# A change to a kernel

A Trainium2 kernel in raw Bass for eight cores. Each change is traced through the code before it is run; then its result is given, and at the end why.

## The inputs

From the reference program:

~~~python
D_MODEL = 1024
BATCH = 16
SEQ = 2048
DEPTH = 2
HEAD_DIM_A = 64
N_HEADS_A = 6
D_A = N_HEADS_A * HEAD_DIM_A
HEAD_DIM_B = 96
N_HEADS_B = 4
D_B = N_HEADS_B * HEAD_DIM_B
POOL_WINDOWS = (2, 4, 8, 16)
N_GROUPS_C = len(POOL_WINDOWS)
GROUP_DIM_C = 64
D_C = N_GROUPS_C * GROUP_DIM_C
D_MIX = D_A + D_B + D_C
D_IN = 2 * D_A + 2 * D_B + D_C
CONV_WIDTH = 31
CHUNK = 128
D_FF = ((8 * D_MODEL // 3 + 255) // 256) * 256
RMS_EPS = 1e-6
LN_EPS = 1e-5
kernel_name = "hybrid_conv_gmlp_pool_block"
def setup_inputs(seed: int = 0) -> dict:
    key = jax.random.key(seed)
    ks = jax.random.split(key, 20)
    n = lambda k, shape, s: jax.random.normal(k, shape, jnp.float32) * s
    L = DEPTH
    return {
        "x": n(ks[0], (BATCH, SEQ, D_MODEL), 1.0),
        "norm1_g": 1.0 + n(ks[1], (L, D_MODEL), 0.02),
        "w_in": n(ks[2], (L, D_MODEL, D_IN), D_MODEL ** -0.5),
        "conv_w": n(ks[3], (L, CONV_WIDTH, D_A), CONV_WIDTH ** -0.5),
        "conv_b": n(ks[4], (L, D_A), 0.01),
        "conv_ln_g": 1.0 + n(ks[5], (L, D_A), 0.02),
        "conv_ln_b": n(ks[6], (L, D_A), 0.01),
        "w_pw": n(ks[7], (L, D_A, D_A), D_A ** -0.5),
        "sg_ln_g": 1.0 + n(ks[8], (L, D_B), 0.02),
        "sg_ln_b": n(ks[9], (L, D_B), 0.01),
        "w_s": n(ks[10], (L, N_HEADS_B, CHUNK, CHUNK), CHUNK ** -0.5),
        "b_s": 1.0 + n(ks[11], (L, N_HEADS_B, CHUNK), 0.02),
        "w_pool": n(ks[12], (L, N_GROUPS_C, GROUP_DIM_C, GROUP_DIM_C), GROUP_DIM_C ** -0.5),
        "pool_scale": 1.0 + n(ks[13], (L, D_C), 0.02),
        "w_out": n(ks[14], (L, D_MIX, D_MODEL), D_MIX ** -0.5),
        "norm2_g": 1.0 + n(ks[15], (L, D_MODEL), 0.02),
        "w_gate_up": n(ks[16], (L, D_MODEL, 2 * D_FF), D_MODEL ** -0.5),
        "w_down": n(ks[17], (L, D_FF, D_MODEL), D_FF ** -0.5),
        "final_g": 1.0 + n(ks[18], (D_MODEL,), 0.02),
    }
~~~

## The kernel

This version passes the check below. Parts that the changes do not touch are left out, as marked.

~~~python
from collections import deque
import numpy as np
import concourse.bass as bass
import concourse.mybir as mybir
from concourse.bass_utils import run_bass_kernel_spmd
F32 = mybir.dt.float32
BF16 = mybir.dt.bfloat16
AF = mybir.ActivationFunctionType
ALU = mybir.AluOpType
D = 1024
S = 2048
NT = 512
NJ = S // NT
DA = 384
DB = 384
# ... lines 16 to 19 left out
ZH = 16
TB = 16
NBLK = S // TB
NI = 8
NG = DA // NI
ND = 3
RMS_EPS = 1e-6
LN_EPS = 1e-5
N_CORES = 8
CHUNKS = [(0, 6), (6, 6), (12, 6), (18, 4)]
NRING = 3
# ... lines 31 to 43 stand in the diff
        self.ops = []
        self.gen = 0
        self.cnt = 0
        self.waited = {}
        self.dma_rr = 0
        self.dma_vals = {}
    @property
    def semkey(self):
        return ("e", self.name, self.gen)
SEM_LIMIT = 30000
N_DMA_SEMS = {"gpsimd": 20, "sync": 24, "scalar": 4}
class Prog:
    def __init__(self):
        self.eng = {n: Eng(n) for n in ("tensor", "vector", "scalar", "gpsimd", "sync")}
# ... lines 58 to 70 stand in the diff
                self.ranged.append(b)
        elif rng is not None:
            assert b.rng == rng, (key, b.rng, rng)
        return b
    def add(self, engname, fn, reads=(), writes=(), dma=False, final=False):
        e = self.eng[engname]
        deps = {}
        def need(tok):
            if tok is None:
                return
            k, v = tok
            if deps.get(k, 0) < v:
                deps[k] = v
        for b in reads:
            need(b.w)
            for o in b.ov:
                need(o.w)
        for b in writes:
            need(b.w)
            for t in b.r.items():
                need(t)
            for o in b.ov:
                need(o.w)
                for t in o.r.items():
                    need(t)
        if dma:
# ... lines 97 to 119 left out
        e.ops.append((fn, waits, tok, dma))
# ... lines 121 to 131 left out
    def emit(self, nc):
        keys = set()
        for e in self.eng.values():
            for fn, waits, tok, dma in e.ops:
# ... lines 136 to 142 left out
        with nc.Block() as block:
            def mk(e):
                def body(eh):
                    for fn, waits, tok, dma in e.ops:
# ... lines 147 to 149 left out
                        ins.then_inc(sems[tok[0]], 16 if dma else 1)
# ... lines 151 to 164 left out
def build_program(nseq=2, depth=2):
    nc = bass.Bass("TRN2", target_bir_lowering=False)
    P = Prog()
    L = depth
    def din(name, shape):
        return nc.dram_tensor(name, list(shape), F32, kind="ExternalInput").ap()
    x_d = din("x", [nseq, S, D])
    w_a_d = din("w_a", [L, 128, 8, 2 * DA])
    w_uv_d = din("w_uv", [L, 128, 8, 2 * DB])
# ... lines 174 to 184 left out
    pv_d = din("pvec", [128, L, NPV])
    final_g_d = din("final_g", [D])
    out_d = nc.dram_tensor("out", [nseq, S, D], F32, kind="ExternalOutput").ap()
    yd = [nc.dram_tensor("yd%d" % i, [S, DA], BF16, kind="Internal").ap() for i in range(2)]
    base = (nc.sbuf_base + 31) // 32 * 32
    top = nc.sbuf_top
    cur = [base]
    B = P.buf
# ... lines 193 to 195 left out
    def alloc(name, shape, dt):
        nb = nbytes(shape, dt)
        off = cur[0]
        cur[0] += nb
        assert cur[0] <= top, (name, cur[0], top)
        return nc.alloc_sbuf_tensor_at(name, list(shape), dt, offset=off)
    identF = alloc("identF", [128, 128], F32)
    identb = alloc("identb", [128, 128], BF16)
    onesb = alloc("onesb", [128, 128], BF16)
    mhalf = alloc("mhalf", [128, 16], F32)
    invcnt = alloc("invcnt", [128, 2, 16], F32)
    invw = alloc("invw", [128, 2], F32)
    M8 = alloc("M8", [128, NI], F32)
    ocS = alloc("ocS", [128, 2], BF16)
    pv = alloc("pv", [128, L, NPV], F32)
    wsT = alloc("wsT", [128, 4, 128], BF16)
    w_pw = alloc("w_pw_sb", [128, 3, DA], BF16)
    wpl = alloc("wpl", [128, 2, 128], BF16)
    dsp = alloc("dsp", [128, 3, 4, 128], BF16)
    sqr = [alloc("sqr%d" % i, [128, NT], BF16) for i in range(2)]
    r1 = alloc("r1", [128, 16], F32)
    r2 = alloc("r2", [128, 16], F32)
    rF = alloc("rF", [128, 16], F32)
    spf = alloc("spf", [128, 8], F32)
# ... lines 220 to 225 stand in the diff
    class AT:
        def __init__(self, name, off, shape, dt):
            self.name = name
            self.off = off
# ... lines 230 to 238 stand in the diff
    w_z = AT("w_z_sb", 12288, [128, 8, DC], BF16)
    w_uv = AT("w_uv_sb", 16384, [128, 8, 2 * DB], BF16)
    wo = AT("wo", 0, [128, 8, D], BF16)
    xb = [AT("xb%d" % j, 28672 + 8192 * j, [128, 8, NT], BF16) for j in range(NJ)]
    h2T = [AT("h2T%d" % j, 28672 + 8192 * j, [128, 8, NT], BF16) for j in range(NJ)]
    ybT = [AT("ybT%d" % j, 28672 + 8192 * j, [128, 3, NT], BF16) for j in range(NJ)]
    yc = [AT("yc%d" % j, 28672 + 8192 * j + 4096, [128, 2, NT], BF16) for j in range(NJ)]
    toep = AT("toep", 61440, [128, NG, ND, NI, TB], BF16)
    xc = AT("xc", 61440, [128, DA, TB], F32)
    ring = [AT("ring%d" % i, 61440 + 8192 * i, [128, 2, 8, 256], BF16) for i in range(NRING)]
    wd = AT("wd", 86016, [128, 6, D], BF16)
# ... lines 250 to 258 stand in the diff
    sig = [AT("sig%d" % i, 116928 + 1536 * i, [128, DA], F32) for i in range(2)]
# ... lines 260 to 266 stand in the diff
    rbc = AT("rbc", 132288, [128, NT], F32)
    cbB = AT("cbB", 132288, [128, DA], F32)
    XSO = [45056, 61440, 77824, 61440]
    xstage = [[AT("xst%d_%d" % (j, q), XSO[j] + 4096 * q, [128, D], F32) for q in range(4)] for j in range(NJ)]
    gFB = AT("gFB", 94208, [128, D], F32)
    osA = [AT("osA%d" % i, 98304 + 4096 * i, [128, D], F32) for i in range(3)]
    osB = [AT("osB%d" % i, 53248 + 4096 * i, [128, D], F32) for i in range(2)]
    osF = [AT("osF%d" % i, 28672 + 4096 * i, [128, D], F32) for i in range(8)]
    banks = [nc.alloc_psum_tensor("bank%d" % i, [128, 512], F32) for i in range(8)]
    bank_rr = [0]
    def next_bank():
        for _ in range(8):
            i = bank_rr[0] % 8
            bank_rr[0] += 1
            b_ = B("bank", i)
            if b_.w is None or len(b_.r) > 0:
                return banks[i], b_
        raise AssertionError("all PSUM banks are held")
    def dma(q, out, in_, reads=(), writes=(), final=False):
        return P.add(q, lambda e, out=out, in_=in_: e.dma_start(out=out, in_=in_), reads=reads, writes=writes,
                     dma=True, final=final)
    def mm(out, pairs, reads, writes, first=True, last=True):
        def fn(e, out=out, pairs=pairs, first=first, last=last):
            n = len(pairs)
            ins = None
            for i, (l, r) in enumerate(pairs):
                ins = e.matmul(out, l, r, start=(first and i == 0), stop=(last and i == n - 1))
            return ins
        return P.add("tensor", fn, reads=reads, writes=writes)
    def mms(groups, reads, writes):
        def fn(e, groups=groups):
            ins = None
            for out, pairs in groups:
                n = len(pairs)
                for i, (l, r) in enumerate(pairs):
                    ins = e.matmul(out, l, r, start=(i == 0), stop=(i == n - 1))
            return ins
        return P.add("tensor", fn, reads=reads, writes=writes)
# ... lines 305 to 311 left out
    def act_op(out, in_, func, reads, writes, scale=None, bias=None):
        def fn(e, out=out, in_=in_, func=func, scale=scale, bias=bias):
            kw = {}
            if scale is not None:
                kw["scale"] = scale
            if bias is not None:
                kw["bias"] = bias
            return e.activation(out=out, in_=in_, func=func, **kw)
        return P.add("scalar", fn, reads=reads, writes=writes)
    def vec(fn, reads, writes):
        return P.add("vector", fn, reads=reads, writes=writes)
    def pool(fn, reads, writes):
        return P.add("gpsimd", fn, reads=reads, writes=writes)
    def tt(out, in0, in1, op, reads, writes, eng="vector"):
        return P.add(eng, lambda e, out=out, in0=in0, in1=in1, op=op: e.tensor_tensor(out=out, in0=in0, in1=in1, op=op),
                     reads=reads, writes=writes)
    def ts(out, in0, s1, s2, op0, op1, reads, writes, eng="vector"):
        def fn(e, out=out, in0=in0, s1=s1, s2=s2, op0=op0, op1=op1):
            if op1 is None:
                return e.tensor_scalar(out=out, in0=in0, scalar1=s1, scalar2=None, op0=op0)
            return e.tensor_scalar(out=out, in0=in0, scalar1=s1, scalar2=s2, op0=op0, op1=op1)
        return P.add(eng, fn, reads=reads, writes=writes)
    def stt(out, in0, scalar, in1, op0, op1, reads, writes):
        return vec(lambda e, out=out, in0=in0, scalar=scalar, in1=in1, op0=op0, op1=op1:
                   e.scalar_tensor_tensor(out=out, in0=in0, scalar=scalar, in1=in1, op0=op0, op1=op1),
                   reads=reads, writes=writes)
    bg = deque()
    lo = deque()
    done = set()
    def push(fn, tag=None, q=None):
        (bg if q is None else q).append((fn, tag))
    def pop(q):
        fn, tag = q.popleft()
        fn()
        if tag is not None:
            done.add(tag)
    def tick(n=1):
        for _ in range(n):
            if bg:
                pop(bg)
            elif lo:
                pop(lo)
    def need(tag):
        while tag not in done:
            pop(bg)
    def need_lo(tag):
        while tag not in done:
            pop(lo)
    def drain():
        while bg:
            pop(bg)
        while lo:
            pop(lo)
    bC = B("consts")
    bPV = B("pv")
    def pvc(l, i):
        return pv[:, l, i:i + 1]
    def bxT(k, j):
        return B("xT", k, j)
    def bxb(j, k):
        return xb[j].b(k, lo=1024 * k, n=1024)
    def bh2(j, k):
        return h2T[j].b(k, lo=1024 * k, n=1024)
    def jc(j):
        return slice(j * NT, (j + 1) * NT)
    def x_dma(s, j):
        for q in range(4):
# ... lines 379 to 393 stand in the diff
        dma("gpsimd", vconv[:].rearrange("p g d t -> p (g d t)"), conv_t_d[l], [], [vconv.b()])
    def wo_b(i):
        return wo.b(i, lo=(0, 6144, 12288)[i], n=(6144, 6144, 4096)[i])
    def load_wo(l, i):
        k0, k1 = (0, 3, 6)[i], (3, 6, 8)[i]
        dma("gpsimd", wo[:, k0:k1, :], w_out_d[l, :, k0:k1, :], [], [wo_b(i)])
    def ring_b(slot, h):
        return ring[slot].b(h, lo=4096 * h, n=4096)
    def load_ring(l, fp, slot):
        for h in range(2):
            dma("gpsimd", ring[slot][:, h], w_gu_d[l, fp, :, h], [], [ring_b(slot, h)])
    def load_wd(l, ci):
        f0, nf = CHUNKS[ci]
        dma("gpsimd", wd[:, 0:nf, :], w_down_d[l, :, f0:f0 + nf, :], [], [wd.b(ci == len(CHUNKS) - 1, n=nf * 2048)])
# ... lines 408 to 414 stand in the diff
    pool(lambda e: e.tensor_copy(out=identb[:], in_=identF[:]), [bC], [bC])
# ... lines 416 to 436 stand in the diff
    def norm_closures(s, l, j, rt, kind, with_xb):
        st = {}
        sqs = {}
        br = B("r", kind, j)
        def sq(k):
            i = sq_rr[0] % len(sqr)
            sq_rr[0] += 1
            sqs[k] = i
            act_op(sqr[i][:], xT[:, k, jc(j)], AF.Square, [bxT(k, j)], [B("sqr", i)])
        def stat(k):
            if k == 0:
                st["bk"], st["bb"] = next_bank()
# ... lines 449 to 456 left out
            P.add("tensor", fn, reads=[B("sqr", i), bC], writes=[bb])
        def mkxb(k):
            if k % 2 == 0:
                ts(xb[j][:, k, :], xT[:, k, jc(j)], pvc(l, PV_G1 + k), None, ALU.mult, None, [bxT(k, j), bPV], [bxb(j, k)])
            else:
                act_op(xb[j][:, k, :], xT[:, k, jc(j)], AF.Copy, [bxT(k, j), bPV], [bxb(j, k)],
                       scale=pvc(l, PV_G1 + k))
        def fin():
            ts(rt[:, 4 * j:4 * j + 4], st["bk"][:, 0:4], RMS_EPS, None, ALU.add, None, [st["bb"]], [br])
            pool(lambda e: e.tensor_tensor(out=rt[:, 4 * j:4 * j + 4], in0=rt[:, 4 * j:4 * j + 4],
                                           in1=mhalf[:, 0:4], op=ALU.pow), [br, bC], [br])
        def step(k):
            if k >= 2:
                stat(k - 2)
            if k < 8:
                if with_xb:
                    mkxb(k)
                sq(k)
        for k in range(9):
            push(lambda k=k: step(k))
        def last():
# ... lines 478 to 484 stand in the diff
        def split():
            c = slice(4 * j, 4 * j + 4)
            vec(lambda e: e.tensor_copy(out=spb[:, 0, :], in_=rt[:, c]), [br], [bs])
            tt(spf[:, 0:4], rt[:, c], spb[:, 0, :], ALU.subtract, [br, bs], [bs])
# ... lines 489 to 507 stand in the diff
            bk, bb = next_bank()
            transposes([(bk[:, q * 128:(q + 1) * 128], xstage[j][q][:, k * 128:(k + 1) * 128], identF[:])
                        for q in range(4)], [xstage[j][q].b() for q in range(4)] + [bC], [bb])
            if k % 2 == 0:
                act_op(xT[:, k, jc(j)], bk[:], AF.Copy, [bb], [bxT(k, j)])
            else:
                vec(lambda e, bk=bk, k=k: e.tensor_copy(out=xT[:, k, jc(j)], in_=bk[:]), [bb], [bxT(k, j)])
            tick()
    def fin_store(s, j, stages):
        br = B("r", "rF", j)
        for q in range(4):
            tb = j * 4 + q
            os_ = stages[tb % len(stages)]
            for hf in range(2):
                bk, bb = next_bank()
                transposes([(bk[:, kk * 128:(kk + 1) * 128],
                             xT[:, hf * 4 + kk, j * NT + q * 128:j * NT + (q + 1) * 128], identF[:])
                            for kk in range(4)], [bxT(hf * 4 + kk, j) for kk in range(4)] + [bC], [bb])
                stt(os_[:, hf * 512:(hf + 1) * 512], bk[:], rF[:, 4 * j + q:4 * j + q + 1],
                    gFB[:, hf * 512:(hf + 1) * 512], ALU.mult, ALU.mult, [bb, br, gFB.b()],
                    [os_.b(hf, lo=2048 * hf, n=2048)])
# ... lines 529 to 538 stand in the diff
        return xc.b(b, lo=2048 * b, n=2048)
    def A(s, l, j):
        need(("r1", s, l, j))
        yt = ytok[j % 2]
        for q in range(4):
# ... lines 544 to 557 stand in the diff
        ydt = yd[s % 2]
        byd = B("yd", s % 2, j)
        dma("sync", ydt[j * NT:(j + 1) * NT, :].rearrange("(q p) c -> p q c", p=128), yt[:],
            [yt.b(q, lo=768 * q, n=768) for q in range(4)], [byd])
# ... lines 562 to 568 stand in the diff
            for i in range(NI):
                def f(part=part, i=i):
                    o = toep[:, part * gs:(part + 1) * gs, :, i, :]
# ... lines 572 to 580 stand in the diff
            bk, bb = next_bank()
            groups = []
            for gp in range(4):
                g = 4 * b + gp
# ... lines 585 to 591 stand in the diff
            tick()
    def lna_closures(s, l):
        bst = [B("bna", i) for i in range(4)]
        allx = [xc_b(b) for b in range(12)]
        def stats(t):
            tq, ti = t // 4, t % 4
            vec(lambda e: e.bn_stats(out=bna[:, ti, 0:6], in_=xc[:, :, t]), allx, [bst[ti]])
            vec(lambda e: e.bn_aggr(out=bna[:, ti, 8:10], in_=bna[:, ti, 0:6]), [bst[ti]], [bst[ti]])
        def fin():
            ts(bna[:, :, 10], bna[:, :, 9], LN_EPS, None, ALU.add, None, bst, bst)
            pool(lambda e: e.tensor_tensor(out=bna[:, :, 10], in0=bna[:, :, 10], in1=mhalf[:, 0:4], op=ALU.pow),
                 bst + [bC], bst)
        def app(t):
            ti = t % 4
            ts(xc[:, :, t], xc[:, :, t], bna[:, ti, 8:9], bna[:, ti, 10:11], ALU.subtract, ALU.mult,
               [bst[ti]] + allx, [B("xh", t)])
        for tq in range(4):
            for ti in range(4):
                push(lambda t=4 * tq + ti: stats(t), None, lo)
            push(fin, None, lo)
            for ti in range(4):
                push(lambda t=4 * tq + ti: app(t), ("lna", s, l, tq) if ti == 3 else None, lo)
    def lnt(s, l, tq):
        need_lo(("lna", s, l, tq))
        for ct in range(3):
            bk, bb = next_bank()
# ... lines 618 to 629 stand in the diff
            mm(bk[:, 0:DB], [(xb[j][:, k, q * 128:(q + 1) * 128], w_uv[:, k, DB:2 * DB]) for k in range(8)], rd, [bb])
# ... lines 631 to 661 stand in the diff
            mm(bk[:, 0:DB].rearrange("p (q d) -> p q d", q=4), [(wsT[:, h, :], vn[:, :, hc])],
               [vn.b(q, lo=768 * q, n=768) for q in range(4)] + [B("wsT")], [bb])
            stt(ybt[:, :, hc], bk[:, 0:DB].rearrange("p (q d) -> p q d", q=4), pvc(l, PV_BS + h), ug[:, :, hc],
                ALU.add, ALU.mult, [bb, bPV] + [ug.b(q, lo=768 * q, n=768) for q in range(4)], [ybt.b()])
    def TR(s, l, j):
        for cts in ((0, 1), (2,)):
            bk, bb = next_bank()
            bv = bk.bitcast(BF16)
            transposes([(bv[:, (ct - cts[0]) * 512 + q * 128:(ct - cts[0]) * 512 + (q + 1) * 128],
                         ybt[:, q, ct * 128:(ct + 1) * 128], identb[:]) for ct in cts for q in range(4)],
# ... lines 672 to 682 stand in the diff
        if j == 0:
            pool(lambda e: e.memset(zc[:, :, 0:ZH], 0.0), [], [zc.b()])
        else:
            act_op(zc[:, :, 0:ZH], zc[:, :, NT:NT + ZH], AF.Copy, [zc.b()], [zc.b()])
        for m in range(2):
# ... lines 688 to 719 stand in the diff
        y = ya[j % 2]
        for n in range(8):
            nc_ = slice(n * 128, (n + 1) * 128)
            bk, bb = next_bank()
            pairs = [(wo[:, i, nc_], y[:, i, :]) for i in range(3)]
            pairs += [(wo[:, 3 + i, nc_], ybT[j][:, i, :]) for i in range(3)]
            pairs += [(wo[:, 6 + i, nc_], yc[j][:, i, :]) for i in range(2)]
            mm(bk[:], pairs, [y.b(), ybT[j].b(), yc[j].b(), wo_b(0), wo_b(1), wo_b(2)], [bb])
            tt(xT[:, n, jc(j)], xT[:, n, jc(j)], bk[:], ALU.add, [bxT(n, j), bb], [bxT(n, j)])
            tick(2)
    def norm2(s, l, j):
        norm_closures(s, l, j, r2, "r2", False)
        hold = {}
        def sink(bk, bb):
            hold["k"] = (bk, bb)
        split_bcast_closures(s, l, j, r2, "r2", sink)
        def sc(k):
            bk, bb = hold["k"]
            stt(h2T[j][:, k, :], xT[:, k, jc(j)], pvc(l, PV_G2 + k), bk[:], ALU.mult, ALU.mult,
                [bxT(k, j), bb, bPV], [bh2(j, k)])
        for k in range(8):
            push(lambda k=k: sc(k), ("h2", s, l, j) if k == 7 else None)
    def act_b(fi, j):
        return act.b(fi, j, lo=4096 * fi + 1024 * j, n=1024)
    def FFN(s, l, after):
        cnt = [0]
        for ci, (f0, nf) in enumerate(CHUNKS):
            last = ci + 1 == len(CHUNKS)
            if ci == 0:
                order = [(fi, j) for j in range(NJ) for fi in range(2)]
# ... lines 750 to 792 left out
            if ci + 1 < len(CHUNKS):
                load_wd(l, ci + 1)
    for s in range(nseq):
        for l in range(L):
            if l == 0:
                def pre(j, s=s):
                    if s > 0:
                        need(("rF", s - 1, L - 1, j))
# ... lines 801 to 804 left out
                    norm_closures(s, 0, j, r1, "r1", True)
# ... lines 806 to 813 left out
                pre(3)
                A(s, l, 2)
            else:
                load_conv(l)
                A(s, l, 0)
                A(s, l, 1)
                A(s, l, 2)
# ... lines 821 to 871 stand in the diff
                WO(s, l, j)
                norm2(s, l, j)
                if j + 2 < NJ:
                    PW(s, l, j + 2)
            nxt = None
            if l + 1 < L:
                nxt = l + 1
            elif s + 1 < nseq:
                nxt = 0
            def after(nxt=nxt):
                if nxt is not None:
                    load_w_a(nxt)
                    load_w_rest(nxt)
            FFN(s, l, after)
    for j in range(NJ):
        need(("rF", nseq - 1, L - 1, j))
        fin_store(nseq - 1, j, osF)
    assert not bg and not lo
# ... lines 890 to 892 left out
def _get_nc(nseq, depth):
    key = (nseq, depth)
    if key not in _NC_CACHE:
        _NC_CACHE[key] = build_program(nseq=nseq, depth=depth)
    return _NC_CACHE[key]
# ... lines 898 to 900 left out
def _layout(inputs):
# ... lines 902 to 911 left out
    ct = np.zeros((l, NI, TB, NG, ND * TB), np.float32)
# ... lines 913 to 951 left out
~~~

## The check

Each version is built for the chip and then run in the instruction-level simulator with its race detector on. The run must end, and the outputs must be finite and agree with the reference within bounds. A version can fail by a data race, a semaphore race, a deadlock, NaN or inf, wrong values, a read of memory that it has not written, or a refusal by the build. The simulator fills memory that was never written with NaN and refuses most reads of bytes that still belong to an earlier tile.

## Change 1, to the kernel above

~~~diff
--- before.py
+++ after.py
@@ -31,13 +31,14 @@
 PV_G1, PV_G2, PV_LNG, PV_LNB, PV_PS, PV_BS = 0, 8, 16, 19, 22, 24
 NPV = 28
 class Buf:
-    __slots__ = ("name", "w", "r", "rng", "ov")
-    def __init__(self, name, rng=None):
+    __slots__ = ("name", "w", "r", "rng", "ov", "grp")
+    def __init__(self, name, rng=None, grp=None):
         self.name = name
         self.w = None
         self.r = {}
         self.rng = rng
         self.ov = []
+        self.grp = grp
 class Eng:
     def __init__(self, name):
         self.name = name
@@ -58,13 +59,15 @@
         self.bufs = {}
         self.ranged = []
         self.final_tokens = []
-    def buf(self, *key, rng=None):
+    def buf(self, *key, rng=None, grp=None):
         b = self.bufs.get(key)
         if b is None:
-            b = Buf(key, rng)
+            b = Buf(key, rng, grp)
             self.bufs[key] = b
             if rng is not None:
                 for o in self.ranged:
+                    if grp is not None and o.grp == grp:
+                        continue
                     if o.rng[0] < rng[1] and rng[0] < o.rng[1]:
                         o.ov.append(b)
                         b.ov.append(o)
@@ -220,6 +223,7 @@
     spb = alloc("spb", [128, 3, 4], BF16)
     bnv = alloc("bnv", [128, 48], F32)
     bna = alloc("bna", [128, 4, 16], F32)
+    pp0 = alloc("pp0", [128, NT], BF16)
     xT = alloc("xT", [128, 8, S], F32)
     AB = cur[0]
     assert AB + 134336 <= top, (AB, top)
@@ -230,9 +234,9 @@
             self.nb = nbytes(shape, dt)
             self.t = nc.alloc_sbuf_tensor_at(name, list(shape), dt, offset=AB + off)
             assert AB + off + self.nb <= top, name
-        def b(self, *tag, lo=0, n=None):
+        def b(self, *tag, lo=0, n=None, grp=None):
             n = self.nb - lo if n is None else n
-            return B(self.name, *tag, rng=(self.off + lo, self.off + lo + n))
+            return B(self.name, *tag, rng=(self.off + lo, self.off + lo + n), grp=grp)
         def __getitem__(self, k):
             return self.t[k]
     w_a = AT("w_a_sb", 0, [128, 8, 2 * DA], BF16)
@@ -250,9 +254,10 @@
     zc = AT("zc", 86016, [128, 2, ZH + NT], F32)
     zF = AT("zF", 90240, [128, ZH + NT], F32)
     zG = AT("zG", 92352, [128, ZH + NT], F32)
-    pp = AT("pp", 94464, [128, 2, NT], BF16)
+    zF0 = AT("zF0", 94464, [128, NT], F32)
+    pp1 = AT("pp1", 96512, [128, NT], BF16)
     y2 = AT("y2", 98304, [128, NBLK + 2, NG], BF16)
-    silT = AT("silT", 98304, [128, 3, S], BF16)
+    silT = AT("silT", 98304, [128, 3, TB, NBLK], BF16)
     act = AT("act", 98304, [128, 6, S], BF16)
     tsil = [AT("tsil%d" % i, 122880 + 2048 * i, [128, NT], F32) for i in range(2)]
     ytok = [AT("ytok%d" % i, 110784 + 3072 * i, [128, 4, DA], BF16) for i in range(2)]
@@ -260,7 +265,7 @@
     vconv = AT("vconv", 120000, [128, NG, ND, TB], BF16)
     ug = AT("ug", 110784, [128, 4, DB], BF16)
     vg = AT("vg", 113856, [128, 4, DB], F32)
-    vn = AT("vn", 120000, [128, 4, DB], BF16)
+    vn2 = [AT("vn%d" % i, (120000, 126144)[i], [128, 4, DB], BF16) for i in range(2)]
     ybt = AT("ybt", 123072, [128, 4, DB], BF16)
     sgB = AT("sgB", 129216, [128, 2, DB], F32)
     ya = [AT("ya%d" % i, 110784 + 3072 * i, [128, 3, NT], BF16) for i in range(2)]
@@ -379,15 +384,16 @@
             tb = 4 * j + q
             dma("sync", xstage[j][q][:], x_d[s, tb * 128:(tb + 1) * 128, :], [], [xstage[j][q].b()])
     def load_w_a(l):
-        dma("gpsimd", w_a[:, :, DA:2 * DA], w_a_d[l, :, :, DA:2 * DA], [], [w_a.b()])
-        dma("gpsimd", w_a[:, :, 0:DA], w_a_d[l, :, :, 0:DA], [], [w_a.b()])
+        dma("gpsimd", w_a[:, :, DA:2 * DA], w_a_d[l, :, :, DA:2 * DA], [], [w_a.b(1, grp="w_a")])
+        dma("gpsimd", w_a[:, :, 0:DA], w_a_d[l, :, :, 0:DA], [], [w_a.b(0, grp="w_a")])
     def load_w_rest(l):
-        dma("gpsimd", w_uv[:, :, DB:2 * DB], w_uv_d[l, :, :, DB:2 * DB], [], [w_uv.b()])
-        dma("gpsimd", w_uv[:, :, 0:DB], w_uv_d[l, :, :, 0:DB], [], [w_uv.b()])
+        dma("gpsimd", w_uv[:, :, DB:2 * DB], w_uv_d[l, :, :, DB:2 * DB], [], [w_uv.b(1, grp="w_uv")])
+        dma("gpsimd", w_uv[:, :, 0:DB], w_uv_d[l, :, :, 0:DB], [], [w_uv.b(0, grp="w_uv")])
         dma("gpsimd", w_z[:], w_z_d[l], [], [w_z.b()])
         dma("gpsimd", w_pw[:], w_pw_d[l], [], [B("w_pw")])
         dma("gpsimd", wpl[:], w_pool_d[l], [], [B("wpl")])
         dma("gpsimd", wsT[:], w_s_d[l], [], [B("wsT")])
+    def mask_ws():
         pool(lambda e: e.affine_select(out=wsT[:], in_=wsT[:], pattern=[[0, 4], [1, 128]], compare_op=ALU.is_ge,
                                        fill=0.0, base=0, channel_multiplier=-1), [B("wsT"), bC], [B("wsT")])
     def load_conv(l):
@@ -408,7 +414,6 @@
     def bwd(ci):
         return wd.b(ci == len(CHUNKS) - 1, n=CHUNKS[ci][1] * 2048)
     x_dma(0, 0)
-    load_w_a(0)
     pool(lambda e: e.memset(identF[:], 1.0), [], [bC])
     pool(lambda e: e.affine_select(out=identF[:], in_=identF[:], pattern=[[-1, 128]], compare_op=ALU.is_equal,
                                    fill=0.0, base=0, channel_multiplier=1), [bC], [bC])
@@ -416,21 +421,23 @@
     pool(lambda e: e.memset(onesb[:], 1.0), [], [bC])
     pool(lambda e: e.memset(mhalf[:], -0.5), [], [bC])
     pool(lambda e: e.memset(ocS[:], 1.0 / 1024.0), [], [bC])
+    load_w_a(0)
+    dma("sync", pv[:], pv_d, [], [bPV])
     x_dma(0, 1)
     x_dma(0, 2)
-    dma("sync", pv[:], pv_d, [], [bPV])
-    pool(lambda e: e.memset(M8[:], 1.0), [], [bC])
+    bC2 = B("consts2")
+    pool(lambda e: e.memset(M8[:], 1.0), [], [bC2])
     pool(lambda e: e.affine_select(out=M8[:], in_=M8[:], pattern=[[-TB, NI]], compare_op=ALU.is_ge,
-                                   fill=0.0, base=0, channel_multiplier=1), [bC], [bC])
+                                   fill=0.0, base=0, channel_multiplier=1), [bC2], [bC2])
     pool(lambda e: e.affine_select(out=M8[:], in_=M8[:], pattern=[[TB, NI]], compare_op=ALU.is_ge,
-                                   fill=0.0, base=TB - 1, channel_multiplier=-1), [bC], [bC])
+                                   fill=0.0, base=TB - 1, channel_multiplier=-1), [bC2], [bC2])
     for m in range(2):
         pool(lambda e, m=m: e.iota(invcnt[:, m, :], [[1, ZH]], base=1, channel_multiplier=0,
-                                   allow_small_or_imprecise_dtypes=True), [], [bC])
+                                   allow_small_or_imprecise_dtypes=True), [], [bC2])
     for m, p0, w in ((0, 0, 2.0), (0, 64, 4.0), (1, 0, 8.0), (1, 64, 16.0)):
-        ts(invcnt[p0:p0 + 64, m, :], invcnt[p0:p0 + 64, m, :], w, None, ALU.min, None, [bC], [bC])
-        vec(lambda e, m=m, p0=p0, w=w: e.memset(invw[p0:p0 + 64, m:m + 1], 1.0 / w), [], [bC])
-    vec(lambda e: e.reciprocal(out=invcnt[:], in_=invcnt[:]), [bC], [bC])
+        ts(invcnt[p0:p0 + 64, m, :], invcnt[p0:p0 + 64, m, :], w, None, ALU.min, None, [bC2], [bC2])
+        vec(lambda e, m=m, p0=p0, w=w: e.memset(invw[p0:p0 + 64, m:m + 1], 1.0 / w), [], [bC2])
+    vec(lambda e: e.reciprocal(out=invcnt[:], in_=invcnt[:]), [bC2], [bC2])
     load_w_rest(0)
     load_conv(0)
     sq_rr = [0]
@@ -478,7 +485,7 @@
             stat(7)
             fin()
         push(last, (kind, s, l, j))
-    def split_bcast_closures(s, l, j, rt, kind, sink):
+    def split_bcast_closures(s, l, j, rt, kind, sink, late=None):
         br = B("r", kind, j)
         bs = B("spl")
         bd = B("dsp")
@@ -489,19 +496,18 @@
             vec(lambda e: e.tensor_copy(out=spb[:, 1, :], in_=spf[:, 0:4]), [bs], [bs])
             tt(spf[:, 4:8], spf[:, 0:4], spb[:, 1, :], ALU.subtract, [bs], [bs])
             vec(lambda e: e.tensor_copy(out=spb[:, 2, :], in_=spf[:, 4:8]), [bs], [bs])
-        def dia(i):
-            for q in range(4):
-                ts(dsp[:, i, q, :], identb[:], spb[:, i, q:q + 1], None, ALU.mult, None, [bs, bC], [bd])
+        def dia():
+            tt(dsp[:].rearrange("p i q t -> p (i q) t"), identb[:].unsqueeze(1).to_broadcast([128, 12, 128]),
+               spb[:].rearrange("p i q -> p (i q)").unsqueeze(2).to_broadcast([128, 12, 128]), ALU.mult,
+               [bs, bC], [bd], eng="gpsimd")
         def bc():
             bk, bb = next_bank()
             mm(bk[:], [(onesb[:], dsp[:, i].rearrange("p q t -> p (q t)")) for i in range(3)], [bd, bC], [bb])
             sink(bk, bb)
         push(split)
-        push(lambda: dia(0))
-        def dia12():
-            dia(1)
-            dia(2)
-        push(dia12)
+        push(dia)
+        if late is not None:
+            late()
         push(bc, (kind + "bc", s, l, j))
     def x_tr(s, j):
         for k in range(8):
@@ -529,10 +535,10 @@
                 tick()
             dma("sync", out_d[s, tb * 128:(tb + 1) * 128, :], os_[:],
                 [os_.b(0, lo=0, n=2048), os_.b(1, lo=2048, n=2048)], [], final=True)
-    def y2b(u):
+    def y2b(u, i):
         if u < 0:
             return y2.b("h", n=2 * 2 * NG)
-        return y2.b(u, lo=(2 + 32 * u) * NG * 2, n=32 * NG * 2)
+        return y2.b(u, i, lo=(2 + 32 * u) * NG * 2, n=32 * NG * 2, grp="y2")
     def toep_b(b):
         return toep.b(b, lo=3072 * b, n=3072)
     def xc_b(b):
@@ -544,14 +550,16 @@
             tc_ = slice(q * 128, (q + 1) * 128)
             rc = r1[:, 4 * j + q:4 * j + q + 1]
             br = B("r", "r1", j)
-            rd = [bxb(j, k) for k in range(8)] + [w_a.b()]
-            bk, bb = next_bank()
-            mm(bk[:, 0:DA], [(xb[j][:, k, tc_], w_a[:, k, DA:2 * DA]) for k in range(8)], rd, [bb])
+            rd = [bxb(j, k) for k in range(8)]
+            bk, bb = next_bank()
+            mm(bk[:, 0:DA], [(xb[j][:, k, tc_], w_a[:, k, DA:2 * DA]) for k in range(8)],
+               rd + [w_a.b(1, grp="w_a")], [bb])
             sg = sig[q % 2]
             act_op(sg[:], bk[:, 0:DA], AF.Sigmoid, [bb, br], [sg.b()], scale=rc)
             tick()
             bk, bb = next_bank()
-            mm(bk[:, 0:DA], [(xb[j][:, k, tc_], w_a[:, k, 0:DA]) for k in range(8)], rd, [bb])
+            mm(bk[:, 0:DA], [(xb[j][:, k, tc_], w_a[:, k, 0:DA]) for k in range(8)],
+               rd + [w_a.b(0, grp="w_a")], [bb])
             stt(yt[:, q, :], bk[:, 0:DA], rc, sg[:], ALU.mult, ALU.mult, [bb, br, sg.b()],
                 [yt.b(q, lo=768 * q, n=768)])
             tick()
@@ -562,7 +570,7 @@
         src = ydt.rearrange("(b t) (i g) -> i t b g", t=TB, i=NI)
         for i in range(NI):
             dma("sync", y2[TB * i:TB * (i + 1), 2 + 32 * j:2 + 32 * (j + 1), :], src[i, :, 32 * j:32 * (j + 1), :],
-                [byd], [y2b(j)])
+                [byd], [y2b(j, i)])
     def toep_closures():
         gs = NG // 3
         for part in range(3):
@@ -572,9 +580,9 @@
                     v = vconv[:, part * gs:(part + 1) * gs, :, :]
                     wr = [toep_b(b) for b in range(4 * part, 4 * part + 4)]
                     if i % 2 == 0:
-                        ts(o, v, M8[:, i:i + 1], None, ALU.mult, None, [vconv.b(), bC], wr)
+                        ts(o, v, M8[:, i:i + 1], None, ALU.mult, None, [vconv.b(), bC2], wr)
                     else:
-                        act_op(o, v, AF.Copy, [vconv.b(), bC], wr, scale=M8[:, i:i + 1])
+                        act_op(o, v, AF.Copy, [vconv.b(), bC2], wr, scale=M8[:, i:i + 1])
                 push(f, None, lo)
     def conv():
         for b in range(12):
@@ -585,7 +593,7 @@
                 groups.append((bk[:, gp * 128:(gp + 1) * 128],
                                [(y2[:, 2 - d:2 - d + NBLK, g], toep[:, g, d].rearrange("p i t -> p (i t)"))
                                 for d in range(ND)]))
-            mms(groups, [y2b(u) for u in range(-1, NJ)] + [toep_b(b)], [bb])
+            mms(groups, [y2b(-1, 0)] + [y2b(u, i) for u in range(NJ) for i in range(NI)] + [toep_b(b)], [bb])
             tt(xc[:, 32 * b:32 * b + 32, :], bk[:].rearrange("p (c t) -> p c t", t=TB),
                cbB[:, 32 * b:32 * b + 32].unsqueeze(2).to_broadcast([128, 32, TB]),
                ALU.add, [bb, cbB.b()], [xc_b(b)])
@@ -618,12 +626,17 @@
             transposes([(bk[:, ti * 128:(ti + 1) * 128], xc[:, ct * 128:(ct + 1) * 128, 4 * tq + ti], identF[:])
                         for ti in range(4)], [B("xh", 4 * tq + ti) for ti in range(4)] + [xc_b(b) for b in range(12)] + [bC],
                        [bb])
-            dst = silT[:, ct, :].rearrange("p (b t) -> p t b", t=TB)[:, 4 * tq:4 * tq + 4, :]
+            dst = silT[:, ct, 4 * tq:4 * tq + 4, :]
             act_op(dst, bk[:].rearrange("p (t b) -> p t b", t=4), AF.Silu, [bb, bPV],
-                   [silT.b(ct, tq, lo=4096 * ct, n=4096)], scale=pvc(l, PV_LNG + ct), bias=pvc(l, PV_LNB + ct))
+                   [silT.b(ct, tq, lo=4096 * ct + 1024 * tq, n=1024)], scale=pvc(l, PV_LNG + ct), bias=pvc(l, PV_LNB + ct))
             tick()
     def V(s, l, j):
-        rd = [bxb(j, k) for k in range(8)] + [w_uv.b()]
+        def vstat(q):
+            bst = B("bnv")
+            vec(lambda e: e.bn_stats(out=bnv[:, q * 6:q * 6 + 6], in_=vg[:, q, :]),
+                [vg.b(q, lo=1536 * q, n=1536)], [bst])
+            vec(lambda e: e.bn_aggr(out=bnv[:, 24 + 2 * q:26 + 2 * q], in_=bnv[:, q * 6:q * 6 + 6]), [bst], [bst])
+        rd = [bxb(j, k) for k in range(8)] + [w_uv.b(1, grp="w_uv")]
         br = B("r", "r1", j)
         for q in range(4):
             bk, bb = next_bank()
@@ -631,31 +644,38 @@
             act_op(vg[:, q, :], bk[:, 0:DB], AF.Gelu, [bb, br], [vg.b(q, lo=1536 * q, n=1536)],
                    scale=r1[:, 4 * j + q:4 * j + q + 1])
             tick()
+            push(lambda q=q: vstat(q))
+            tick()
         bst = B("bnv")
-        for q in range(4):
-            vec(lambda e, q=q: e.bn_stats(out=bnv[:, q * 6:q * 6 + 6], in_=vg[:, q, :]),
-                [vg.b(q, lo=1536 * q, n=1536)], [bst])
-        for q in range(4):
-            vec(lambda e, q=q: e.bn_aggr(out=bnv[:, 24 + 2 * q:26 + 2 * q], in_=bnv[:, q * 6:q * 6 + 6]), [bst], [bst])
-        mvv = bnv[:, 24:32].rearrange("p (q t) -> p q t", t=2)
-        ts(bnv[:, 32:36], mvv[:, :, 1], LN_EPS, None, ALU.add, None, [bst], [bst])
-        pool(lambda e: e.tensor_tensor(out=bnv[:, 32:36], in0=bnv[:, 32:36], in1=mhalf[:, 0:4], op=ALU.pow),
-             [bst, bC], [bst])
-        for q in range(4):
+        vn = vn2[j % 2]
+        def pw():
+            mvv = bnv[:, 24:32].rearrange("p (q t) -> p q t", t=2)
+            ts(bnv[:, 32:36], mvv[:, :, 1], LN_EPS, None, ALU.add, None, [bst], [bst])
+            pool(lambda e: e.tensor_tensor(out=bnv[:, 32:36], in0=bnv[:, 32:36], in1=mhalf[:, 0:4], op=ALU.pow),
+                 [bst, bC], [bst])
+        def ap1(q):
             stt(vg[:, q, :], vg[:, q, :], bnv[:, 24 + 2 * q:25 + 2 * q], sgB[:, 0, :], ALU.subtract, ALU.mult,
                 [vg.b(q, lo=1536 * q, n=1536), bst, sgB.b()], [vg.b(q, lo=1536 * q, n=1536)])
+        def ap2(q):
             stt(vn[:, q, :], vg[:, q, :], bnv[:, 32 + q:33 + q], sgB[:, 1, :], ALU.mult, ALU.add,
                 [vg.b(q, lo=1536 * q, n=1536), bst, sgB.b()], [vn.b(q, lo=768 * q, n=768)])
+        push(pw)
+        for q in range(4):
+            push(lambda q=q: ap1(q))
+        for q in range(4):
+            push(lambda q=q: ap2(q), ("vn", s, l, j) if q == 3 else None)
     def U(s, l, j):
-        rd = [bxb(j, k) for k in range(8)] + [w_uv.b()]
+        rd = [bxb(j, k) for k in range(8)] + [w_uv.b(0, grp="w_uv")]
         br = B("r", "r1", j)
         for q in range(4):
             bk, bb = next_bank()
             mm(bk[:, 0:DB], [(xb[j][:, k, q * 128:(q + 1) * 128], w_uv[:, k, 0:DB]) for k in range(8)], rd, [bb])
             act_op(ug[:, q, :], bk[:, 0:DB], AF.Gelu, [bb, br], [ug.b(q, lo=768 * q, n=768)],
                    scale=r1[:, 4 * j + q:4 * j + q + 1])
-            tick()
+            tick(2)
     def SP(s, l, j):
+        need(("vn", s, l, j))
+        vn = vn2[j % 2]
         for h in range(4):
             hc = slice(96 * h, 96 * h + 96)
             bk, bb = next_bank()
@@ -672,11 +692,11 @@
                        [ybt.b(), bC], [bb])
             act_op(ybT[j][:, cts[0]:cts[-1] + 1, :].rearrange("p c t -> p (c t)"), bv[:, 0:512 * len(cts)], AF.Copy,
                    [bb], [ybT[j].b()])
-            tick()
-    def Zprep(s, l, j):
+            tick(2)
+    def Zprep(s, l, j, late=None):
         def sink(bk, bb):
             act_op(rbc[:], bk[:], AF.Copy, [bb], [rbc.b()])
-        split_bcast_closures(s, l, j, r1, "r1", sink)
+        split_bcast_closures(s, l, j, r1, "r1", sink, late)
     def Z(s, l, j):
         need(("r1bc", s, l, j))
         rd = [bxb(j, k) for k in range(8)] + [w_z.b()]
@@ -688,32 +708,52 @@
             bk, bb = next_bank()
             mm(bk[:], [(w_z[:, k, m * 128:(m + 1) * 128], xb[j][:, k, :]) for k in range(8)], rd, [bb])
             tt(zc[:, m, ZH:ZH + NT], bk[:], rbc[:], ALU.mult, [bb, rbc.b()], [zc.b()])
-            tick()
+            tick(2)
         W = ZH + NT
+        z0, z1 = zc[:, 0, :], zc[:, 1, :]
+        def pt(out, i0, i1, rd, wr):
+            tt(out, i0, i1, ALU.add, rd, wr, eng="gpsimd")
+        def m0():
+            pt(zG[:, 1:W], z0[:, 1:W], z0[:, 0:W - 1], [zc.b()], [zG.b()])
+            pt(zF0[64:128, :], zG[64:128, ZH:W], zG[64:128, ZH - 2:W - 2], [zG.b()], [zF0.b()])
+            pt(zF0[0:64, :], z0[0:64, ZH:W], z0[0:64, ZH - 1:W - 1], [zc.b()], [zF0.b()])
+        def m1():
+            pt(zG[:, 1:W], z1[:, 1:W], z1[:, 0:W - 1], [zc.b(), zF0.b()], [zG.b()])
+            pt(zF[:, 3:W], zG[:, 3:W], zG[:, 1:W - 2], [zG.b()], [zF.b()])
+            pt(zG[:, 7:W], zF[:, 7:W], zF[:, 3:W - 4], [zF.b()], [zG.b()])
+            pt(zF[64:128, ZH:W], zG[64:128, ZH:W], zG[64:128, ZH - 8:W - 8], [zG.b()], [zF.b()])
+            pool(lambda e: e.tensor_copy(out=zF[0:64, ZH:W], in_=zG[0:64, ZH:W]), [zG.b()], [zF.b()])
+        def fin(m):
+            f = zF0[:, :] if m == 0 else zF[:, ZH:W]
+            fb = zF0.b() if m == 0 else zF.b()
+            zm = zc[:, m, :]
+            out, ob = (pp0, B("pp0")) if m == 0 else (pp1, pp1.b())
+            stt(out[:], f, invw[:, m:m + 1], zm[:, ZH:W], ALU.mult, ALU.subtract, [fb, zc.b(), bC2], [ob])
+            if j == 0:
+                tt(f[:, 0:ZH], f[:, 0:ZH], invcnt[:, m, :], ALU.mult, [fb, bC2], [fb])
+                tt(out[:, 0:ZH], f[:, 0:ZH], zm[:, ZH:2 * ZH], ALU.subtract, [fb, zc.b()], [ob])
+        m0()
+        m1()
+        for i in range(4):
+            push(lambda: None)
+        push(lambda: fin(0))
+        for i in range(4):
+            push(lambda: None)
+        push(lambda: fin(1), ("pp", s, l, j))
+    def PM(s, l, j):
+        need(("pp", s, l, j))
         for m in range(2):
-            zm = zc[:, m, :]
-            tt(zG[:, 1:W], zm[:, 1:W], zm[:, 0:W - 1], ALU.add, [zc.b()], [zG.b()], eng="gpsimd")
-            tt(zF[:, 3:W], zG[:, 3:W], zG[:, 1:W - 2], ALU.add, [zG.b()], [zF.b()], eng="gpsimd")
-            if m == 1:
-                tt(zG[:, 7:W], zF[:, 7:W], zF[:, 3:W - 4], ALU.add, [zF.b()], [zG.b()], eng="gpsimd")
-                tt(zF[:, 15:W], zG[:, 15:W], zG[:, 7:W - 8], ALU.add, [zG.b()], [zF.b()], eng="gpsimd")
-            act_op(zF[0:64, ZH:W], zG[0:64, ZH:W], AF.Copy, [zG.b()], [zF.b()])
-            stt(pp[:, m, :], zF[:, ZH:W], invw[:, m:m + 1], zm[:, ZH:W], ALU.mult, ALU.subtract,
-                [zF.b(), zc.b(), bC], [pp.b()])
-            if j == 0:
-                tt(zF[:, ZH:2 * ZH], zF[:, ZH:2 * ZH], invcnt[:, m, :], ALU.mult, [zF.b(), bC], [zF.b()])
-                tt(pp[:, m, 0:ZH], zF[:, ZH:2 * ZH], zm[:, ZH:2 * ZH], ALU.subtract, [zF.b(), zc.b()], [pp.b()])
-    def PM(s, l, j):
-        for m in range(2):
-            bk, bb = next_bank()
-            mm(bk[:], [(wpl[:, m, :], pp[:, m, :])], [pp.b(), B("wpl")], [bb])
+            bk, bb = next_bank()
+            mm(bk[:], [(wpl[:, m, :], (pp0 if m == 0 else pp1)[:])], [B("pp0") if m == 0 else pp1.b(), B("wpl")], [bb])
             act_op(yc[j][:, m, :], bk[:], AF.Identity, [bb, bPV], [yc[j].b()], scale=pvc(l, PV_PS + m))
     def PW(s, l, j):
         y = ya[j % 2]
         for co in range(3):
             bk, bb = next_bank()
-            mm(bk[:], [(w_pw[:, ci, co * 128:(co + 1) * 128], silT[:, ci, jc(j)]) for ci in range(3)],
-               [silT.b(ci, tq, lo=4096 * ci, n=4096) for ci in range(3) for tq in range(4)] + [B("w_pw")], [bb])
+            mm(bk[:].rearrange("p (b t) -> p b t", t=TB),
+               [(w_pw[:, ci, co * 128:(co + 1) * 128],
+                 silT[:, ci, :, 32 * j:32 * (j + 1)].rearrange("p t b -> p b t")) for ci in range(3)],
+               [silT.b(ci, tq, lo=4096 * ci + 1024 * tq, n=1024) for ci in range(3) for tq in range(4)] + [B("w_pw")], [bb])
             act_op(y[:, co, :], bk[:], AF.Copy, [bb], [y.b()])
             tick()
     def WO(s, l, j):
@@ -821,51 +861,40 @@
             dma("sync", sgB[:, 0, :], sg_ln_g_d[l].partition_broadcast(128), [], [sgB.b()])
             dma("sync", sgB[:, 1, :], sg_ln_b_d[l].partition_broadcast(128), [], [sgB.b()])
             dma("sync", cbB[:], conv_b_d[l].partition_broadcast(128), [], [cbB.b()])
-            pool(lambda e: e.memset(y2[:, 0:2, :], 0.0), [], [y2b(-1)])
+            pool(lambda e: e.memset(y2[:, 0:2, :], 0.0), [], [y2b(-1, 0)])
             need(("r1", s, l, 3))
             toep_closures()
             A(s, l, 3)
             drain()
+            mask_ws()
+            V(s, l, 0)
+            U(s, l, 0)
             load_wo(l, 0)
             load_wo(l, 1)
-            V(s, l, 0)
-            U(s, l, 0)
-            conv()
+            def cv():
+                while bg:
+                    pop(bg)
+                conv()
+            Zprep(s, l, 0, cv)
             lna_closures(s, l)
-            Zprep(s, l, 0)
-            SP(s, l, 0)
-            V(s, l, 1)
-            Z(s, l, 0)
-            Zprep(s, l, 1)
-            TR(s, l, 0)
-            U(s, l, 1)
-            PM(s, l, 0)
-            SP(s, l, 1)
-            V(s, l, 2)
-            Z(s, l, 1)
-            Zprep(s, l, 2)
-            TR(s, l, 1)
-            U(s, l, 2)
-            PM(s, l, 1)
-            SP(s, l, 2)
-            V(s, l, 3)
-            Z(s, l, 2)
-            Zprep(s, l, 3)
-            TR(s, l, 2)
-            U(s, l, 3)
-            PM(s, l, 2)
-            SP(s, l, 3)
-            lnt(s, l, 0)
-            Z(s, l, 3)
-            load_wo(l, 2)
-            TR(s, l, 3)
-            lnt(s, l, 1)
-            lnt(s, l, 2)
-            lnt(s, l, 3)
+            for j in range(NJ):
+                Z(s, l, j)
+                if j + 1 < NJ:
+                    Zprep(s, l, j + 1)
+                    need(("vn", s, l, j))
+                    V(s, l, j + 1)
+                SP(s, l, j)
+                TR(s, l, j)
+                if j + 1 < NJ:
+                    U(s, l, j + 1)
+                else:
+                    for tq in range(4):
+                        lnt(s, l, tq)
+                    load_wo(l, 2)
+                PM(s, l, j)
             for fp in range(NRING):
                 load_ring(l, fp, fp)
             PW(s, l, 0)
-            PM(s, l, 3)
             load_wd(l, 0)
             PW(s, l, 1)
             for j in range(NJ):
~~~

### Trace

**Step 1. The hunks in order.**
- `Buf` and `Prog.buf` gain `grp`: ranged buffers of one group are no longer linked through `ov`.
- `pp0` is a new fixed tile of 1024 bytes; `AT.b` passes `grp`.
- `zF0` at 94464, `pp1` at 96512; `silT` becomes `[128, 3, TB, NBLK]`; `vn2` at 120000 and 126144.
- `w_a`, `w_uv` loads are tagged by half; `mask_ws` leaves `load_w_rest`.
- Setup is reordered; `M8`, `invcnt`, `invw` move to `bC2`.
- `dia` is one gpsimd `tensor_tensor` over 12 blocks; `late` hook before `bc`.
- `y2b(u, i)`, with group "y2", goes through the `A` DMAs and `conv`.
- `lnt` and `PW` use the new `silT` layout.
- `V` defers statistics and normalisation; `U`, `TR`, `Z` tick more; `SP` needs "vn".
- `Z` computes window sums on gpsimd and defers `fin`; `PM` needs "pp".
- The main schedule becomes a loop over `j`.

**Step 2. Does it fit?** Fixed tiles, small ones rounded up to 32 bytes: identF, identb and onesb 1024; mhalf, invcnt, invw, M8, ocS 64+128+32+32+32 = 288; pv 224; wsT 1024; w_pw 2304; wpl 512; dsp 3072; sqr 2048; r1, r2, rF 192; spf, spb 64; bnv 192; bna 256; pp0 1024. That sums to 12224. With xT 65536 and the region's 134336 the total is 212096. The SBUF page of the Trainium skill gives about 208 KiB usable, 212992 bytes, so 896 bytes remain. `nc.sbuf_base` and `nc.sbuf_top` are not printed, so a reserve larger than 896 bytes would trip the assertion. That is a small residual risk.

**Step 3. Region neighbours.** zG ends at 92352+2112 = 94464; zF0 ends at 96512; pp1 ends at 97536, below y2 at 98304. vn2[0] spans 120000..123072, ybt reaches 126144, vn2[1] reaches 129216, where sgB starts. None of these simultaneously used tiles collides. Overlaps with toep (61440..98304), gFB, wd and tsil stay linked by range.

**Step 4. Can a group hide a real conflict?** The two w_a writes touch columns DA:2DA and 0:DA, disjoint bytes. `A` reads columns DA:2DA under `w_a.b(1, grp="w_a")` and 0:DA under `b(0)`, matching the loads. `V` reads DB:2DB under `w_uv.b(1)`, `U` the other half under `b(0)`. A wo load overlaps both halves through `ov`, so it waits for both readers. For y2, DMA i writes partitions 16i..16i+15, and `conv` reads all 32 pairs plus `y2b(-1, 0)`. For u=0 the range starts at 192 bytes, exactly where the halo ends; u=3 ends at 12480, the tile's size. The eight DMAs may now overlap in time. Whether two in flight share a semaphore is decided in lines 97 to 119, left out; no printed line shows a fault.

**Step 5. Constants and mask.** Every printed reader of M8, invcnt and invw names `bC2`: toep closures, `fin`, the setup chain. identb, onesb, mhalf and ocS stay on `bC`. pv is loaded before any popped `mkxb`. `mask_ws` runs once per (s, l) after `drain()`, and each (s, l) has one `load_w_rest`, the first at setup and later ones in `after`. SP follows it, so wsT is masked exactly once.

**Step 6. `dia`.** Out is dsp as [128, 12, 128], in0 identb broadcast on dim 1, in1 spb's 12 values broadcast on dim 2. Block i*4+q receives identb times spb[i, q], the old result. All operands are SBUF, so gpsimd's lack of PSUM access does not matter. Writers of spb and readers of dsp are tied by `bs` and `bd`.

**Step 7. `late` and cbB.** rbc and cbB share 132288. Does bc's sink overwrite cbB before `conv`? `Zprep(s, l, 0, cv)` pushes split and dia; `cv` pops everything and runs `conv()`; only then is `bc` pushed. The rbc write is thus recorded after conv's cbB reads and waits on them through `ov`.

**Step 8. V closures.** At j=0 each vstat is popped by the following tick. Then nine closures are pushed, `U` pops eight, and `cv` pops the last with the "vn" tag. At j=1, bg holds the fins, padding and Zprep closures first, so vstats lag; FIFO keeps vstat(0..3), pw, ap1, ap2 in order. `need(("vn", s, l, j))` stands before `V(j+1)`, so vg and bnv are consumed before reuse. `V(j+1)` targets the other vn slot while SP(j) reads its own. `U(j+1)` follows SP(j), protecting ug. At j=3, `SP` pops up to "vn" 3, which V(3) pushed in iteration 2, so no empty deque is popped.

**Step 9. Window sums.** m0: zG[t]=z[t]+z[t-1]; zF0[64:128] adds zG[t-2], window 4; zF0[0:64] is window 2. m1: zG 2, zF 4 from index 3, zG 8 from index 7, upper zF adds zG[8:W-8], window 16, and lower zF copies window 8. The lowest zG index read is 8, which was written. zF at 16..527 is written on both halves before fin(1). These match 2, 4, 8, 16.

**Step 10. Deferred `fin` against the next Z.** `Z(j+1)` rewrites the zc halo and zF0. PM(j) executes `need(("pp", s, l, j))` first, so both fins have been recorded and their reads order those writes. At j=0 the correction uses f's first 16 columns and zc[16:32], with invcnt. pp0 and pp1 are written before PM reads them under the same names.

**Step 11. xb reuse.** ybT[j] and yc[j] lie in xb[j]. Readers are A, V, U and Z of j. For j=1, V(1) and U(1) run in iteration 0, Z(1) opens iteration 1, and TR(1), PM(1) follow. j=0 and j=3 follow the same pattern. load_wo(2) covers w_z and comes after Z(3).

**Step 12. silT layout.** lnt writes t 4tq..4tq+3, 128 blocks, 1024 bytes at 4096ct+1024tq, matching its buffer. PW for j reads b 32j..32j+31 and all 16 t, permuted to (b, t), giving tokens 16b+t, exactly tile j in order. The output view is 32 by 16 = 512 fp32 elements, one bank. Reader and writer ranges agree, and y2's overlap remains linked.

**Step 13. Banks and queues.** New closures take no bank except bc, which writes and reads in the same closure. Outer code allocates and writes a bank before any tick. After PM(3), "pp" was the last bg entry; lnt for tq=3 empties lo. WO therefore starts from empty queues, and the final assertion is undisturbed.

**Step 14. Weighing.** No printed line shows a fault. The riskiest new access is deferred `fin` reading zc and zF while Z(j+1) rewrites them; `need(("pp", s, l, j))` in PM closes it. Residual risk lies in the 896-byte space margin and the unseen DMA semaphore handling. The forecast is a pass.

Verdict before the run: it passes the check (chance of passing: 86 in 100).

### Result

The version passed the check. It also gave the right result on a Trainium2 chip.

## Why change 1 passed

A near version read memory that it had not written, or went out of bounds:

~~~text
RuntimeError: Attempt to read data for sbuf tensor cbB_117 (id: 80) accessed memory that's potentially conflicting with
  - rbc_116 (line 235, 
~~~

From that version to this one:

~~~diff
--- before.py
+++ after.py
@@ -486,5 +486,5 @@
             fin()
         push(last, (kind, s, l, j))
-    def split_bcast_closures(s, l, j, rt, kind, sink):
+    def split_bcast_closures(s, l, j, rt, kind, sink, late=None):
         br = B("r", kind, j)
         bs = B("spl")
@@ -507,4 +507,6 @@
         push(split)
         push(dia)
+        if late is not None:
+            late()
         push(bc, (kind + "bc", s, l, j))
     def x_tr(s, j):
@@ -692,8 +694,8 @@
                    [bb], [ybT[j].b()])
             tick(2)
-    def Zprep(s, l, j):
+    def Zprep(s, l, j, late=None):
         def sink(bk, bb):
             act_op(rbc[:], bk[:], AF.Copy, [bb], [rbc.b()])
-        split_bcast_closures(s, l, j, r1, "r1", sink)
+        split_bcast_closures(s, l, j, r1, "r1", sink, late)
     def Z(s, l, j):
         need(("r1bc", s, l, j))
@@ -870,6 +872,9 @@
             load_wo(l, 0)
             load_wo(l, 1)
-            Zprep(s, l, 0)
-            conv()
+            def cv():
+                while bg:
+                    pop(bg)
+                conv()
+            Zprep(s, l, 0, cv)
             lna_closures(s, l)
             for j in range(NJ):
~~~

The easiest place to break is the overlay of `rbc` and `cbB`, both at 132288. `conv()` reads `cbB` in all twelve of its adds and calls `tick()` after each. The closure `bc` writes `rbc` through the sink of `Zprep`.

The near version called `Zprep(s, l, 0)` and then `conv()`. The queue `bg` therefore already held `bc`, and a tick inside `conv()` could pop it between two adds. The dependency list would then order the write after the earlier reads, but later adds would still read `cbB` from bytes now owned by `rbc`. The message names that pair: a read of `cbB_117` conflicting with `rbc_116`. Which add met it first is not printed.

In this version `cv` empties `bg` and runs `conv()` as `late()`, before `push(bc, ...)`. No tick of `conv()` can reach `bc`. Its `rbc` write is recorded after the last `cbB` read and waits for it through `ov`. `split` and `dia` now run ahead of the convolution, popped by `cv`; in the near version they were popped by ticks inside `conv()`.

The rule that most reads of bytes now owned by another tile are refused comes from the stated check, and the message shows it for this read. That the `rbc` write falls between two `cbB` reads follows from the recorded order and the waits that `add` derives from it.

The trace in hindsight. The forecast was right. Step 7 decided it, though step 14 ranked the `zc`/`zF` reuse as riskier.

Step 4, "A wo load overlaps both halves", is false of `w_uv`, the tile just named: `wo` spans 0..16384 and `w_uv` starts at 16384. It holds for `w_a`.

Step 9, "The lowest zG index read is 8", is false: the `zF[:, 3:W]` add reads `zG[:, 1:W - 2]`, from index 1, which is written.

Step 13, "writes and reads in the same closure", is false for "r2": `hold["k"] = (bk, bb)` keeps the bank for eight later `sc` closures.

Steps 2 and 4 left doubts on unprinted lines, the space limits and the DMA semaphores. The build settles the space; the check and the chip run showed no semaphore fault.

To carry over. When deferred closures are popped by ticks inside another routine, check for each closure already queued whether it writes bytes overlaid on a tile which that routine still reads; dependency tracking orders the accesses but does not preserve the old data.
